# Two-layer transformer trunk: gated linear attention, sparse attention, two MoE blocks

A Trainium2 kernel in Tile, and a series of changes to it. Each change is traced through the code, then its result is given.

The kernel runs two layers over 512 tokens in four row tiles: layer 0 mixes tokens by gated linear attention, layer 1 by compressed and block attention over `order`, and each is followed by a 16-expert MoE with 96 slots per expert and a dense fallback. TensorE multiplies fp16 high and low halves in three products that accumulate in PSUM banks, while ScalarE and VectorE make the halves. Weight units arrive by DMA as fp32 in `wst`, `wsu` or, through `fetch_aside`, `wha` tiles, and `split` turns each into an fp16 pair in a `wha` (three slots) or `whl` (four slots) tile. GpSimd builds one-hot tiles, low halves and masks, and issues the indirect adds of the expert outputs. Tracked reads and writes give the semaphores, a tile's slot is released after its last reader, and `behind` adds issue-order edges.

## The inputs

The reference program's inputs, by name, type and shape:

~~~text
x: float32 [1, 512, 1024]
gla_w_in: float32 [1, 1024, 3088]
gla_w_gate_up: float32 [1, 16, 512]
gla_b_gate: float32 [1, 512]
gla_norm_g: float32 [1, 256]
gla_w_out: float32 [1, 1024, 1024]
nsa_w_in: float32 [1, 1024, 2608]
nsa_w_cmp_k1: float32 [1, 2048, 256]
nsa_w_cmp_k2: float32 [1, 256, 64]
nsa_w_cmp_v1: float32 [1, 2048, 256]
nsa_w_cmp_v2: float32 [1, 256, 64]
nsa_cmp_pe: float32 [1, 32, 64]
nsa_w_out: float32 [1, 1024, 1024]
moe_w_router: float32 [1024, 16]
moe_b_router: float32 [16]
moe_w_gate: float32 [2, 16, 1024, 256]
moe_w_up: float32 [2, 16, 1024, 256]
moe_w_down: float32 [2, 16, 256, 1024]
ln_g: float32 [2, 2, 1024]
ln_b: float32 [2, 2, 1024]
~~~

## The kernel

This version passes the check below. Parts that the changes do not touch are left out, as marked.

~~~python
import math
from contextlib import ExitStack, contextmanager
import concourse.bass as bass
import concourse.tile as tile
from concourse import mybir
from concourse._compat import with_exitstack
from concourse.masks import make_identity
F32 = mybir.dt.float32
F16 = mybir.dt.float16
BF16 = mybir.dt.bfloat16
I32 = mybir.dt.int32
U8 = mybir.dt.uint8
AF = mybir.ActivationFunctionType
OP = mybir.AluOpType
AX = mybir.AxisListType
P = 128
D = 1024
KT = 8
NT = 4
S = 512
WS = 64.0
IWS = 1.0 / WS
ALPHA = 4 ** 0.25
EPS = 1e-5
NE = 16
CAP = 96
SLOTS = NE * CAP
GTOP = 16.0
PUMPS = (5, 5, 5, 5, 5, 5, 5, 5, 5, 5, 5, 5, 5, 8, 5, 4, 5, 5, 5, 5)
HI_BY = 'daeeee'
LO_BY = 'pdp'
OUT_POOL = (0, 1), (1, 1), (2, 1)
PRELUDE = ("r0 r1 o0 t2 r2 oa s2 ob rt rs c0 r3 t3 s3 c1 xb",
           "r0 r1 xa o0 t2 oa s2 r2 rt ob rs c0 r3 t3 s3 c1 xb")
ATTN_FILL = {3: (9, 11, 11, 14), 2: (17, 18, 19, 23), 1: (25, 28, 33), 0: (32,)}
AHEAD = 2
HOT_BY = "ddp"
UNIT_BY = "dddppppppp"
NSA_FIRST = (4, 6, 8, 0)
OTT = 1
REST_AT = (0, 2, 3, 4)
CMP_AT = 4
SPLIT_AT = (5, 6, 8, 11)
SPLIT_BY = 'dddd'
STAGE_AT = 14
AHEAD_AT = 18, 20
WCH = 4
NB = 12
NST = 3
NSU = 4
NHL = dict(l=4, a=3)
RINGS = "aaallll" * 3 + "aaalllll" * 3 + "aaa", "aaallll" * 7
KEEP = 3
HS = 16.0
HINT = mybir.BranchHintType.__args__[0]
NEG = -1e30
class Trunk:
    def __init__(self, ctx, tc, a, out):
        self.ctx, self.tc, self.nc, self.a, self.out = ctx, tc, tc.nc, a, out
        pool = lambda name, bufs, **kw: ctx.enter_context(tc.tile_pool(name=name, bufs=bufs, **kw))
# ... lines 61 to 64 left out
        self.dr = pool("dr", 1, space=bass.MemoryType.DRAM)
        self.ph, self.big, self.na2 = None, None, 0
        self.hl, self.ring, self.unit = dict(l=self.wp), False, 0
        self.queue, self.lazy = [], []
        self.consts()
    @contextmanager
    def phase(self, name, na2=0, **kw):
        old = self.ph, self.big, self.na2
        with self.tc.tile_pool(name=name, bufs=1, reuse_waits="tile", **kw) as p:
            self.ph = p
# ... lines 75 to 78 left out
    def table_of(self, func, after=None):
        with self.behind(after):
            self.nc.scalar.activation(self.tmp([P, 1], F32, "warm", 1), self.identf[:, 0:1], func)
    def later(self, *fns):
        self.queue.extend(fns)
    def pump(self, n=None):
        for _ in range(len(self.queue)):
            self.queue.pop(0)()
        n = len(self.lazy) if n is None else min(n, len(self.lazy))
        for _ in range(n):
            self.lazy.pop(0)()
    def drain(self):
        while self.queue or self.lazy:
            self.pump()
    def const(self, shape, dt, name):
        return self.cst.tile(shape, dt, name=name, tag=name)
    def bank(self, dt=F32):
        return self.ps.tile([P, 512] if dt == F32 else [P, 1024], dt, name="bank", tag="bank")
    def xtile(self, name):
        return self.xp.tile([P, D], F32, name=name, tag="x", bufs=5)
    def A2(self, name="A2"):
        return self.big.tile([P, D], F32, name=name, tag="A2", bufs=self.na2)
    def row(self, name):
        return self.xp.tile([P, D], F32, name=name, tag="T", bufs=5)
    def xt_tile(self, name="xt"):
        return self.xp.tile([P, 2, KT, P], F16, name=name, tag="T", bufs=5)
    def tmp(self, shape, dt, tag, bufs=2):
        return self.ph.tile(shape, dt, name=tag, tag=tag, bufs=bufs)
# ... lines 107 to 113 left out
    def load_small(self, group, pool):
        src = self.a["small_" + group]
        sm = pool.tile(list(src.shape), F32, name="small_" + group, tag="small_" + group)
# ... lines 117 to 121 left out
    def bcast(self, name, row, n, pool=None, tag=None):
        t = (pool or self.cst).tile([P, n], F32, name=tag or name, tag=tag or name)
        self.nc.sync.dma_start(t, bass.AP(tensor=row.tensor, offset=row.offset, ap=[[0, P], [1, n]]))
        return t
    def ln_params(self, i):
        r = []
        for n in ("lng", "lnb"):
            row = self.a[n][i:i + 1]
            t = self.xp.tile([P, D], F32, name=n, tag="ln", bufs=2)
# ... lines 131 to 133 left out
    def fetch(self, src, slot=None, eng=None, spare=False, cuts=1, each=None):
# ... lines 135 to 137 left out
        if spare:
            st = self.wb.tile([P, 2048], F32, name="wsu", tag="wsu", bufs=NSU)
        else:
            st = self.wp.tile([P, 2048], F32, name="wst", tag="wst", bufs=NST)
# ... lines 142 to 147 left out
    def split(self, unit, after=(), eng=None, each=None):
        nc = self.nc
        st, slot = unit
        hl = self.hl[slot].tile([P, 2, 2048], F16, name="wh" + slot, tag="wh" + slot, bufs=NHL[slot])
        with self.behind(*after):
            for c in range(WCH):
                if each:
                    each(c)
                s = slice(c * 2048 // WCH, (c + 1) * 2048 // WCH)
                self.hi_ins = nc.scalar.activation(hl[:, 0, s], st[:, s], AF.Copy, scale=WS)
                if eng is None:
                    nc.vector.scalar_tensor_tensor(hl[:, 1, s], st[:, s], WS, hl[:, 0, s], op0=OP.mult, op1=OP.subtract)
                else:
                    eng.tensor_scalar(st[:, s], st[:, s], WS, 1.0, op0=OP.mult, op1=OP.mult)
                    eng.tensor_sub(hl[:, 1, s], st[:, s], hl[:, 0, s])
        return hl[:, 0], hl[:, 1]
    def fetch_aside(self, src, slot="l"):
        t = self.hl["a"].tile([P, 2, 2048], F16, name="wha", tag="wha", bufs=NHL["a"])
        st = t.rearrange("p i n -> p (i n)").bitcast(F32)
        self.nc.sync.dma_start(st, src)
        return st, slot
    def load_unit(self, src, after=(), slot=None, eng=None, spare=False, cuts=1, by=None):
        return self.split(self.fetch(src, slot, eng, spare, cuts), after, by)
    def fetch_to(self, n):
        for u in range(self.fetched, min(n, 3 * NE)):
            src = self.a["moe"][self.layer, u // 3, u % 3]
            self.st[u] = self.fetch(src, spare=(u - self.base) % (NST + NSU) >= NST)
            self.fetched += 1
    def take(self, n, after=(), eng=None):
        for u in range(self.taken, min(self.taken + n, 3 * NE)):
            self.W[u // 3].append(self.split(self.st.pop(u), after, eng))
            self.taken += 1
            if self.room:
                self.fetch_to(self.taken + NST + NSU)
    def moe_ahead(self, layer, first=()):
        n = len(first)
        self.layer, self.unit, self.ring, self.room = layer, n, True, False
        self.fetched = self.taken = self.base = n
        self.W, self.st = [[] for _ in range(NE)], {}
        self.W[0].extend(first)
        self.fetch_to(n + NST)
    @contextmanager
    def behind(self, *ins):
        with ExitStack() as order:
            for i in ins:
                if i is not None:
                    order.enter_context(self.tc.issue_after(i.ins))
            yield
    def split_small(self, src, n, name, pool):
        nc = self.nc
        scale = WS
        hl = pool.tile([P, 2, n], F16, name=name, tag=name)
        nc.scalar.activation(hl[:, 0], src, AF.Copy, scale=scale)
        nc.vector.scalar_tensor_tensor(hl[:, 1], src, scale, hl[:, 0], op0=OP.mult, op1=OP.subtract)
        return hl
    def hilo(self, hi, lo, src):
        self.hi_ins = self.nc.scalar.activation(hi, src, AF.Copy)
        return self.nc.vector.tensor_sub(lo, src, hi)
    def mm3(self, out, terms, hi, lo):
        nc = self.nc
        n = len(terms)
        for i, (l, r) in enumerate(terms):
            nc.tensor.matmul(out, hi(l), hi(r), start=(i == 0), stop=False)
            nc.tensor.matmul(out, hi(l), lo(r), start=False, stop=False)
            nc.tensor.matmul(out, lo(l), hi(r), start=False, stop=(i == n - 1))
    def proj_stationary(self, w, c0, xT):
        nc = self.nc
        ps = self.bank()
# ... lines 216 to 233 left out
    def transpose_split(self, src, name):
        nc = self.nc
        xt = self.xt_tile(name)
        for half in range(2):
            ps = self.bank()
            for j in range(4):
                k = half * 4 + j
                nc.tensor.transpose(ps[:, j * P:(j + 1) * P], src[:, k * P:(k + 1) * P], self.identf)
            v = ps.rearrange("p (k t) -> p k t", k=4)
            self.split_ins = self.hilo(xt[:, 0, half * 4:half * 4 + 4], xt[:, 1, half * 4:half * 4 + 4], v)
        return [xt[:, 0], xt[:, 1]]
# ... lines 245 to 255 left out
    def ln_stats(self, r, half):
        self.stats_ins = self.nc.vector.bn_stats(self.bn[:, half], r[:, half * 512:half * 512 + 512])
    def layer_norm(self, r, lng, lnb):
        _, mean, z, _ = self.ln_scale()
        return self.ln_final(r, lng, lnb, mean, z)
    def ln_final(self, r, lng, lnb, mean, z):
        V = self.nc.vector
# ... lines 263 to 268 left out
    def ln_scale(self):
        V = self.nc.vector
# ... lines 271 to 280 left out
    def finish_out(self, store):
        nc = self.nc
        V = nc.vector
# ... lines 284 to 345 left out
    def out_proj(self, t, half, post=True, us=(0, 1)):
        nc = self.nc
        w, lng, lnb = self.op
        if half == 0:
            self.r = self.xtile(f"r{t}")
            self.bn = self.tmp([P, 2, 6], F32, "bn", 4)
        r = self.r
        if us[0] == 0:
            self.op_ps = self.bank()
        ps = self.op_ps
        for u in us:
            self.proj_moving(ps[:, u * 256:(u + 1) * 256], w[half * 2 + u], self.oT[t])
        if us[-1] == 0:
            return
        hs = slice(half * 512, half * 512 + 512)
        nc.vector.scalar_tensor_tensor(r[:, hs], ps, IWS / ALPHA, self.x[t][:, hs], op0=OP.mult, op1=OP.add)
        self.ln_stats(r, half)
        if half == 1:
            self.ln_ins = self.layer_norm(r, lng, lnb)
            self.x[t] = r
            if post:
                self.later(lambda: self.finish(t))
    def finish(self, t):
        self.turn(t)
        self.score(t)
    def turn(self, t):
        self.xT[t] = self.transpose_split(self.x[t], f"xt{t}")
        self.turned = self.hi_ins
    def score(self, t):
        nc, xt = self.nc, self.xT[t]
        o = self.bank()[:, :NE]
        for k in range(KT):
            s = slice(k * NE, (k + 1) * NE)
            nc.tensor.matmul(o, xt[0][:, k], self.wr[:, 0, s], start=(k == 0), stop=False)
            nc.tensor.matmul(o, xt[0][:, k], self.wr[:, 1, s], start=False, stop=False)
            nc.tensor.matmul(o, xt[1][:, k], self.wr[:, 0, s], start=False, stop=(k == KT - 1))
        self.scored = nc.scalar.activation(self.rt["rs"][:, t], o, AF.Tanh, scale=0.5 * IWS)
    def gla(self):
        nc, a = self.nc, self.a
        sm = self.small
        W = a["gla_in"]
# ... lines 387 to 394 left out
        xT = [self.ph.tile([P, KT, S], F16, name=f"xT{i}", tag="xT", bufs=2) for i in range(2)]
# ... lines 396 to 438 left out
        B = lambda name: self.big.tile([P, S], F32, name=name, tag="B", bufs=NB)
        c64 = lambda t: t.rearrange("p (c i) -> p c i", i=64)
        pair = lambda t: t.rearrange("p (a b i) -> p a b i", b=2, i=64)
        E, Z = [], []
# ... lines 443 to 448 left out
        def gates():
# ... lines 450 to 460 left out
            for h in range(4):
# ... lines 462 to 465 left out
                d = self.big.tile([P, 16], F32, name=f"dec{h}", tag=f"dec{h}")
# ... lines 467 to 488 left out
            def scores():
                s1, s2 = self.bank(), self.bank()
                for p in range(4):
                    ps_ = slice(p * P, (p + 1) * P)
                    nc.tensor.matmul(s1[:, ps_], kk[:, ps_], q[:, ps_], start=True, stop=True)
                for p in range(4):
                    ps_ = slice(p * P, (p + 1) * P)
                    nc.tensor.matmul(s2[:64, ps_], ken[:, p * P:p * P + 64], q[:, ps_],
                                     start=True, stop=True)
                nc.vector.copy_predicated(t.rearrange("p (a i) -> p a i", a=4), msk_b,
                                          s1.rearrange("p (a i) -> p a i", a=4))
                nc.scalar.copy(t[:64].rearrange("p (a i) -> p a i", a=4)[:, :, 64:],
                               s2[:64].rearrange("p (a i) -> p a i", a=4)[:, :, 64:])
                pt = self.bank()
                for p in range(4):
                    nc.tensor.transpose(pt[:, p * P:(p + 1) * P], kt2[:, p * P:(p + 1) * P], self.identf)
                k2T[h] = B("k2T")
                nc.scalar.copy(k2T[h], pt)
# ... lines 507 to 540 left out
        def heads(p):
            T = lambda shape, dt, tag, bufs: self.big.tile(shape, dt, name=tag, tag=tag, bufs=bufs)
# ... lines 543 to 599 left out
    def moe_consts(self):
# ... lines 601 to 618 left out
        self.yslots = self.dr.tile([SLOTS, D], F32, name="yslots")
# ... lines 620 to 631 left out
    def route_begin(self):
        R = lambda shape, name, dt=F32: self.hl["a"].tile(shape, dt, name="rt_" + name, tag="rt_" + name)
# ... lines 634 to 636 left out
    def route_tiles(self, t0, n):
        V = self.nc.vector
        def T(shape, name, dt=F32):
            full = [P, shape[1] * 3 // n] + shape[2:]
            return self.hl["a"].tile(full, dt, name="rt_" + name, tag="rt_" + name)[:, :shape[1]]
        r = self.rt
        ts = slice(t0, t0 + n)
        bi = T([P, n, NE], "bi")
        V.scalar_tensor_tensor(bi, r["rs"][:, ts], 0.5, self.brh[:, None, :].to_broadcast([P, n, NE]), op0=OP.mult,
                               op1=OP.add)
        gv = bi.rearrange("p t (g e) -> p (t g) e", e=4)
        m4 = 4 * n
        s6 = T([P, m4, 6], "s6")
        V.tensor_add(s6[:, :, 0:2], gv[:, :, 0:4:2], gv[:, :, 1:4:2])
        V.tensor_add(s6[:, :, 2:4], gv[:, :, 0:2], gv[:, :, 2:4])
        V.tensor_add(s6[:, :, 4], gv[:, :, 0], gv[:, :, 3])
        V.tensor_add(s6[:, :, 5], gv[:, :, 1], gv[:, :, 2])
        t1 = T([P, m4], "t1")
        V.tensor_reduce(t1, s6, axis=AX.X, op=OP.max)
        rk = self.grank[:, None, :].to_broadcast([P, n, 4])
        t3 = t1.rearrange("p (t g) -> p t g", t=n)
        m, eq = T([P, n], "m"), T([P, n, 4], "eq")
        V.tensor_reduce(m, t3, axis=AX.X, op=OP.max)
        V.tensor_tensor(eq, t3, m[:, :, None].to_broadcast([P, n, 4]), op=OP.is_ge)
        V.tensor_mul(eq, eq, rk)
        m2, ing = T([P, n], "m2"), r["ing"][:, ts]
        V.tensor_reduce(m2, eq, axis=AX.X, op=OP.max)
        V.tensor_tensor(ing, rk, m2[:, :, None].to_broadcast([P, n, 4]), op=OP.is_equal)
        ge, gt = T([P, m4, 4, 4], "ge", F16), T([P, m4, 4, 4], "gt", F16)
        vi, vj = gv[:, :, :, None].to_broadcast([P, m4, 4, 4]), gv[:, :, None, :].to_broadcast([P, m4, 4, 4])
        V.tensor_tensor(ge, vj, vi, op=OP.is_ge)
        V.tensor_tensor(gt, vj, vi, op=OP.is_gt)
        V.tensor_mul(ge, ge, self.lower[:, None].to_broadcast([P, m4, 4, 4]))
        V.tensor_tensor(gt, gt, ge, op=OP.max)
        cnt = r["cnt"][:, 4 * t0:4 * t0 + m4]
        V.tensor_reduce(cnt, gt, axis=AX.X, op=OP.add)
        ingb = ing.rearrange("p t g -> p (t g)")[:, :, None].to_broadcast([P, m4, 4])
        o = r["o16"][:, ts].rearrange("p t (g e) -> p (t g) e", e=4)
        V.scalar_tensor_tensor(o, cnt, 2.0, ingb, op0=OP.is_lt, op1=OP.mult)
    def route_slots(self, ts, total=False):
        nc = self.nc
        V = nc.vector
# ... lines 679 to 694 left out
    def route(self):
        nc = self.nc
        T = lambda shape, name, dt=F32: self.tmp(shape, dt, "rt_" + name, 1)
        V = nc.vector
# ... lines 699 to 727 left out
        V.tensor_scalar(gw, gw, 1.0 / ALPHA, None, op0=OP.mult)
        gm = self.tmp([P, NT, NE], F32, "rt_gm", 2)
        V.tensor_mul(gm, oh[:, 0], gw[:, 0][:, :, None].to_broadcast([P, NT, NE]))
        g2 = T([P, NT, NE], "g2")
        V.tensor_mul(g2, oh[:, 1], gw[:, 1][:, :, None].to_broadcast([P, NT, NE]))
        V.tensor_add(gm, gm, g2)
        fit = T([P, 1], "fit")
        V.tensor_scalar(fit, cm, float(CAP), None, op0=OP.is_le)
        gs = T([P, NT, NE], "gs")
        V.tensor_scalar(gs, gm, fit, None, op0=OP.mult)
        gh = self.tmp([P, NT, NE, 2], F16, "rt_gh", 1)
        V.tensor_copy(gh[..., 0], gs)
        self.gated = V.tensor_sub(gh[..., 1], gs, gh[..., 0])
        return gi, gh, gm, ci
    def moe(self, layer, xT, ahead=()):
        nc, a = self.nc, self.a
        self.room = True
        self.fetch_to(self.taken + NST + NSU)
        xs = [None] * NT
        def rows(t):
            v = xs[t] = self.tmp([P, 2, D], F16, "xs", NT)
            nc.scalar.activation(v[:, 0], self.x[t], AF.Copy)
            eng = nc.vector if t == self.order[2] else nc.gpsimd
            self.xs_ins = eng.tensor_sub(v[:, 1], self.x[t], v[:, 0])
        XH, part = {}, {}
        def hot(e, ts, eng):
            if ts[0] == self.order[0]:
                part[e] = self.tmp([P, NT, CAP], F16, "ohe", 4), []
            for t in ts:
                eng.tensor_scalar(part[e][0][:, t], self.icap, self.px[:, t, e:e + 1], None, op0=OP.is_equal)
        def collect(e, ts):
            oh, banks = part[e]
            for half in range(2):
                if ts[0] == self.order[0]:
                    banks.append(self.bank())
                for j in range(4):
                    k = half * 4 + j
                    for t in ts:
                        for i in range(2):
                            nc.tensor.matmul(banks[half][:, j * CAP:(j + 1) * CAP], xs[t][:, i, k * P:(k + 1) * P], oh[:, t],
                                             start=(j == 0 and t == self.order[0] and i == 0),
                                             stop=(t == self.order[-1] and i == 1), skip_group_check=True)
                if ts[-1] == self.order[-1]:
                    if half == 0:
                        XH[e] = self.tmp([P, 2, KT, CAP], F16, "xh", 3), oh
                    xh = XH[e][0]
                    v = banks[half][:, :4 * CAP].rearrange("p (k c) -> p k c", k=4)
                    self.hilo(xh[:, 0, half * 4:half * 4 + 4], xh[:, 1, half * 4:half * 4 + 4], v)
        def transposed(e):
            if e >= NE - KEEP:
# ... lines 778 to 783 left out
                nc.scalar.copy(self.ohT[:CAP, e - NE + KEEP], pt[:CAP, :S])
        def dispatch(e):
            if e < NE:
                with self.behind(self.xs_ins):
                    hot(e, self.order, nc.gpsimd)
                collect(e, self.order)
                transposed(e)
        early, last = self.order[:3], self.order[3]
        self.px = self.tmp([P, NT, NE], F32, "rt_px", 2)
        def slots():
            self.route_slots(early)
            for e in range(AHEAD):
                hot(e, early, nc.gpsimd if HOT_BY[e] == "p" else nc.vector)
        def split_second():
            self.take(4 - self.taken, (self.ln_ins,))
        def o0():
            self.out_proj(last, 0)
            self.mark2 = self.stats_ins
        acts = dict(r0=lambda: rows(early[0]), r1=lambda: rows(early[1]), r2=lambda: rows(early[2]), r3=lambda: rows(last),
                    o0=o0, oa=lambda: self.out_proj(last, 1, False, (0,)),
                    ob=lambda: self.out_proj(last, 1, False, (1,)), t2=lambda: self.turn(early[2]),
                    s2=lambda: self.score(early[2]), rt=lambda: self.route_tiles(min(early), 3), rs=slots,
                    c0=lambda: collect(0, early), c1=lambda: collect(1, early),
                    c2=lambda: collect(2, early), t3=lambda: self.turn(last),
                    s3=lambda: self.score(last), xa=lambda: self.take(3 - self.taken), xb=split_second)
        for name in PRELUDE[layer].split():
            acts[name]()
        self.route_tiles(last, 1)
        self.moe_ln = self.ln_params(2 * layer + 1)
        self.route_slots([last], True)
        for e in range(AHEAD):
            hot(e, [last], nc.vector)
        for e in range(AHEAD):
            collect(e, [last])
        gi, gh, gm, ci = self.route()
        self.tc.mark_branch_hint_location(f"dense{layer}", HINT, [mybir.EngineType.PE])
        first, part_e = [], {}
        def up(e):
            wg, wu, _ = self.W[e]
            xh, oh = XH.pop(e)
            hp = self.bank()
            for i, w in enumerate((wg, wu)):
                for fb in range(2):
                    o = hp[:, (2 * i + fb) * CAP:(2 * i + fb + 1) * CAP]
                    for k in range(KT):
                        s = slice(k * 256 + fb * P, k * 256 + fb * P + P)
                        nc.tensor.matmul(o, w[0][:, s], xh[:, 0, k], start=(k == 0), stop=False)
                        nc.tensor.matmul(o, w[1][:, s], xh[:, 0, k], start=False, stop=False)
                        nc.tensor.matmul(o, w[0][:, s], xh[:, 1, k], start=False, stop=(k == KT - 1))
            o = hp[:CAP, 4 * CAP:4 * CAP + 2]
            for t in range(NT):
                nc.tensor.matmul(o, oh[:, t], gh[:, t, e], start=(t == 0), stop=(t == NT - 1))
            g = self.tmp([P, 3], F32, "gslot", 2)
            gs = g[:CAP, 0:1]
            sg = self.tmp([P, 2 * CAP], F32, "sg", 2)
            sg_ins = nc.scalar.activation(sg, hp[:, :2 * CAP], AF.Silu, scale=IWS)
            h = self.tmp([P, 2 * CAP], F32, "h", 2)
            self.h_ins = nc.vector.scalar_tensor_tensor(h, hp[:, 2 * CAP:4 * CAP], HS * IWS, sg, op0=OP.mult, op1=OP.mult)
            hh = self.tmp([P, 2, 2, CAP], F16, "hh", 2)
            self.hilo(hh[:, 0], hh[:, 1], h.rearrange("p (f c) -> p f c", f=2))
            nc.scalar.activation(g[:CAP, 1:3], o, AF.Copy, scale=IWS / HS, accum_out=gs)
            part_e[e] = hh, gs
            return sg_ins
        def down(e):
            wd = self.W[e][2]
            hh, gs = part_e.pop(e)
            if e >= NE - KEEP:
                yh = self.row("yh").bitcast(F16).rearrange("p (i d) -> p i d", i=2)
                self.yh.append(yh)
            else:
                y = self.row("y")
            for n in range(2):
                py = self.bank()
                for fb in range(2):
                    s = slice(fb * D + n * 512, fb * D + n * 512 + 512)
                    nc.tensor.matmul(py[:CAP], hh[:, 0, fb], wd[0][:, s], start=(fb == 0), stop=False)
                    nc.tensor.matmul(py[:CAP], hh[:, 0, fb], wd[1][:, s], start=False, stop=False)
                    nc.tensor.matmul(py[:CAP], hh[:, 1, fb], wd[0][:, s], start=False, stop=(fb == 1))
                ns = slice(n * 512, (n + 1) * 512)
                if e >= NE - KEEP:
                    nc.scalar.activation(yh[:CAP, 0, ns], py[:CAP], AF.Copy, scale=gs)
                    nc.vector.scalar_tensor_tensor(yh[:CAP, 1, ns], py[:CAP], gs, yh[:CAP, 0, ns], op0=OP.mult,
                                                   op1=OP.subtract)
                else:
                    nc.scalar.activation(y[:CAP, ns], py[:CAP], AF.Copy, scale=gs)
            if e < NE - KEEP:
                nc.scalar.dma_start(self.yslots[e * CAP:(e + 1) * CAP, :], y[:CAP])
            if e == NE - KEEP - 1:
                for c, t in ((0, 0), (0, 1), (1, 0), (0, 2), (1, 1), (0, 3), (1, 2), (1, 3)):
                    j = c * NT + t
                    nc.gpsimd.indirect_dma_start(
                        out=self.x[t], out_offset=None, in_=self.yslots[:],
                        in_offset=bass.IndirectOffsetOnAxis(ap=gi[:, j:j + 1], axis=0), compute_op=OP.add)
        for e in range(NE):
            sg_ins = up(e)
            if e == 0:
                self.take(6 - self.taken, (self.h_ins,))
                self.dense_moe(layer, xT, gm, ci)
            if e + 2 >= AHEAD:
                dispatch(e + 2)
            self.take(3, () if e else (sg_ins,))
            if e == NE - 2:
                first = [self.load_unit(src, slot="l") for src in ahead]
                self.ring = False
                continue
            if e == NE - 1:
                down(NE - 2)
            down(e)
        return first
    def dense_moe(self, layer, xT, gm, ci):
        nc, tc, a = self.nc, self.tc, self.a
        load = nc.values_load(ci[0:1, 0:1], min_val=0, max_val=2 * S)
        with tc.If(load > CAP, label=f"dense{layer}"):
            dm = self.tmp([P, NT, NE], F32, "rt_dm", 1)
            nc.vector.tensor_scalar(dm, gm, IWS / HS, None, op0=OP.mult)
            with tc.For_i(0, NE, 1) as e:
                buf = self.row("dw")
                st, hl = buf[:, :512], buf[:, 512:].bitcast(F16).rearrange("p (i n) -> p i n", i=2)
                def load_piece(i, c):
                    src = a["moe"][layer, bass.ds(e, 1), i].rearrange("o p f -> (o p) f")
                    nc.sync.dma_start(st, src[:, c * 512:(c + 1) * 512])
                    nc.scalar.activation(hl[:, 0], st, AF.Copy, scale=WS)
                    nc.vector.scalar_tensor_tensor(hl[:, 1], st, WS, hl[:, 0], op0=OP.mult, op1=OP.subtract)
                    return hl[:, 0], hl[:, 1]
                def product(out, lhs, rhs, start, stop):
                    nc.tensor.matmul(out, lhs[0], rhs[0], start=start, stop=False)
                    nc.tensor.matmul(out, lhs[0], rhs[1], start=False, stop=False)
                    nc.tensor.matmul(out, lhs[1], rhs[0], start=False, stop=stop)
                banks = [self.bank() for _ in range(NT)]
                gu = []
                for i in range(2):
                    b = banks[2 * i:2 * i + 2]
                    for c in range(4):
                        w = load_piece(i, c)
                        for f in range(2):
                            for t in range(NT):
                                o = b[f][:, t * P:(t + 1) * P]
                                for k in range(2):
                                    s = slice(k * 256 + f * P, k * 256 + f * P + P)
                                    x = [xT[t][u][:, c * 2 + k] for u in range(2)]
                                    product(o, [v[:, s] for v in w], x, c == k == t == 0,
                                            (c, k, t) == (3, 1, NT - 1))
                    gu.append(b)
                sg = self.tmp([P, 2, KT, CAP], F16, "xh", 3).rearrange("p i k c -> p (i k c)")[:, :2 * S].bitcast(F32)
                hh = self.xtile("dhh").bitcast(F16).rearrange("p (i f s) -> p i f s", i=2, f=2)
                for f in range(2):
                    nc.scalar.activation(sg, gu[0][f], AF.Silu, scale=IWS)
                    nc.vector.scalar_tensor_tensor(sg, gu[1][f], HS * IWS, sg, op0=OP.mult, op1=OP.mult)
                    self.hilo(hh[:, 0, f], hh[:, 1, f], sg)
                for n in range(2):
                    py = banks
                    for f in range(2):
                        w = load_piece(2, f * 2 + n)
                        for t in range(NT):
                            ts = slice(t * P, (t + 1) * P)
                            product(py[t], [hh[:, u, f, ts] for u in range(2)], w, f == 0, f == 1)
                    for t in range(NT):
                        v = self.x[t][:, n * 512:(n + 1) * 512]
                        nc.vector.scalar_tensor_tensor(v, py[t], dm[:, t, bass.ds(e, 1)], v, op0=OP.mult, op1=OP.add)
    def nsa_consts(self):
        nc = self.nc
        T = lambda shape, name, dt=BF16: self.tmp(shape, dt, name, 1)
# ... lines 946 to 979 left out
    def nsa(self, first):
# ... lines 981 to 983 left out
        T = lambda shape, name, dt=F16, bufs=1: self.tmp(shape, dt, name, bufs)
        PT = lambda shape, name, dt=F16: base.tile(shape, dt, name=name, tag=name, bufs=1)
# ... lines 986 to 993 left out
    def nsa_proj(self, first, PT):
        nc, a = self.nc, self.a
        pool = self.ph
        T = lambda shape, name, dt=F16, bufs=1: pool.tile(shape, dt, name=name, tag=name, bufs=bufs)
        sm = self.small
        W = a["nsa_in"]
# ... lines 1000 to 1004 left out
        V = [[PT([P, 4, 129], f"V{b}{t}") for t in range(NT)] for b in range(2)]
        VF = [[PT([P, 4, 65], f"VF{b}{t}", F32) for t in range(NT - 1)] for b in range(2)]
# ... lines 1007 to 1009 left out
        PE = lambda shape, name, dt=F16: pool.tile(shape, dt, name=name, tag="pe", bufs=4)
# ... lines 1011 to 1140 left out
        QT = {}
# ... lines 1142 to 1163 left out
        def maxima(g):
# ... lines 1165 to 1207 left out
            else:
                waiting.append(rest)
        steps = [("c", "k"), ("k", 0), ("k", 1), ("q", 0)]
        evacs = {"c": evac_c, "k": evac_k, "v": evac_v, "q": evac_q}
# ... lines 1212 to 1267 left out
        def v1(tp):
            project("v", 1, ws[7], tp)
        def cv(b):
            compress("v", b, ws[8 + b])
        rest = lambda: v1(0), lambda: v1(1), lambda: cv(0), lambda: cv(1)
        return (kcA, kcB, vc, kA, kB, V, VF, qA, qB, gate), rest
    def nsa_attn(self, T, pool, early, rest, kcA, kcB, vc, kA, kB, V, VF, qA, qB, gate):
# ... lines 1275 to 1277 left out
        qb = lambda g, t: qB[g][:70, t]
        def split(hi, lo, src, ps=None, share=False):
            i = cnt[0]
            cnt[0] += 1
            how = HI_BY[i % len(HI_BY)]
            if how == "e" and ps is not None:
                self.exp_ins = nc.scalar.activation(hi, ps, AF.Exp)
            elif how in "ea":
                nc.scalar.activation(hi, src, AF.Copy)
            else:
                nc.vector.tensor_copy(hi, src)
            if share and ps is not None and LO_BY[i % len(LO_BY)] == "p":
                nc.gpsimd.tensor_sub(lo, src, hi)
            else:
                nc.vector.tensor_sub(lo, src, hi)
        def cmp_scores(t):
            cs = self.bank()
            nc.tensor.matmul(cs.rearrange("p (h q) -> p h q", h=4), self.identb,
                             self.cmt[:, t][:, None, :].to_broadcast([P, 4, P]), start=True, stop=False,
                             skip_group_check=True)
            for g in range(4):
                gs = slice(g * 32, (g + 1) * 32)
                nc.tensor.matmul(cs[gs], kcA[:, gs], qa(g, t), start=False, stop=False, skip_group_check=True,
                                 tile_position=(0, g * 32))
                nc.tensor.matmul(cs[gs], kcB[:70, gs], qb(g, t), start=False, stop=(g == 3), skip_group_check=True,
                                 tile_position=(0, g * 32))
            pc = T([P, S], "pf", F32, 3)
            nc.scalar.activation(pc, cs, AF.Exp)
            pch = T([P, 2, S], "pch", F16, 2)
            split(pch[:, 0], pch[:, 1], pc)
            return pch
        def scores(t, g, b):
            ph = self.wp.tile([P, 4, 2, S], F16, name="ph", tag="wst", bufs=NST)
            for j in range(t, -1, -1):
                st = self.bank()
                js = slice(j * P, (j + 1) * P)
                nc.tensor.matmul(st, kA[b][:, g, js], qa(g, t), start=True, stop=False)
                nc.tensor.matmul(st, kB[b][:70, g, js], qb(g, t), start=False, stop=True)
                exact = j == t < NT - 1
                pf = ph[:, j].rearrange("p i q -> p (i q)").bitcast(F32) if exact else T([P, S], "pf", F32, 3)
                self.exp_ins = nc.scalar.activation(pf, st, AF.Exp)
                if j == t:
                    v = pf.rearrange("p (h q) -> p h q", h=4)
                    nc.gpsimd.affine_select(v, v, pattern=[[0, 4], [1, P]], compare_op=OP.is_ge, fill=0.0,
                                            base=0, channel_multiplier=-1)
                if not exact:
                    split(ph[:, j, 0], ph[:, j, 1], pf, None if j == t else st, t == NT - 1)
            return ph
        def pv(t, g, b, ph):
            ob = self.bank()
            for h in range(4):
                hs = slice(h * P, (h + 1) * P)
                o0 = ob[:, h * 65:(h + 1) * 65]
                exact = t < NT - 1
                if exact:
                    pf = ph[:, t].rearrange("p i q -> p (i q)").bitcast(F32)
                    nc.tensor.matmul(o0, pf[:, hs], VF[b][t][:, g], start=True, stop=(t == 0))
                last = t if exact else t + 1
                for j in range(last):
                    nc.tensor.matmul(o0, ph[:, j, 0, hs], V[b][j][:, g, 0:65], start=(j == 0 and not exact), stop=False)
                    nc.tensor.matmul(o0[:, :64], ph[:, j, 0, hs], V[b][j][:, g, 65:129], start=False, stop=False)
                    nc.tensor.matmul(o0, ph[:, j, 1, hs], V[b][j][:, g, 0:65], start=False, stop=(j == last - 1))
            return ob
        def cmp_pv(g, pch):
            gs = slice(g * 32, (g + 1) * 32)
            ob = self.bank()
            for h in range(4):
                hs = slice(h * P, (h + 1) * P)
                o0 = ob[:, h * 65:(h + 1) * 65]
                nc.tensor.matmul(o0, pch[gs, 0, hs], vc[gs, 0:65], start=True, stop=False, tile_position=(g * 32, 0))
                nc.tensor.matmul(o0[:, :64], pch[gs, 0, hs], vc[gs, 65:129], start=False, stop=False,
                                 tile_position=(g * 32, 0))
                nc.tensor.matmul(o0, pch[gs, 1, hs], vc[gs, 0:65], start=False, stop=True, tile_position=(g * 32, 0))
            return ob
        def combine(t, g, i, ob, o, first):
            cf = T([P, 4], "ocf", F32, 4)
            den = ob[:, 64:260:65]
# ... lines 1355 to 1361 left out
            cb = cf[:, :, None].to_broadcast([P, 4, 64])
            if first:
                nc.vector.tensor_mul(og, v, cb)
            else:
                tt = T([P, 4, 64], "ott", F32, OTT)
                nc.vector.tensor_mul(tt, v, cb)
                (nc.gpsimd if t else nc.vector).tensor_add(og, og, tt)
        order = [(3, g, b) for b in range(2) for g in range(4)]
        order += [(t, g, b) for t in (2, 1, 0) for g in range(4) for b in range(2)]
        pch, o, ph = {}, {}, {}
        def begin(i):
            if i < len(order):
                t, g, b = order[i]
                if g == 0 and b == 0:
                    if t < 3:
                        pch[t] = cmp_scores(t)
                    o[t] = self.row("o")
                ph[i] = scores(t, g, b)
        fill, moe_first = [], []
        begin(0)
        begin(1)
        for i, (t, g, b) in enumerate(order):
            begin(i + 2)
            if i in REST_AT:
                for j in range(REST_AT.count(i)):
                    rest[0]()
                    rest = rest[1:]
            if t < 3 and b == 0:
                combine(t, g, 0, cmp_pv(g, pch[t]), o[t], True)
            combine(t, g, 1 + b, pv(t, g, b, ph.pop(i)), o[t], t == 3 and b == 0)
            self.pump()
            if i == REST_AT[-1]:
                self.drain()
                ph_, self.ph = self.ph, pool
                early.close()
                self.hl["a"] = self.ctx.enter_context(self.tc.tile_pool(name="wa1", bufs=1, side="right",
                                                                        reuse_waits="tile"))
                self.ph = ph_
                self.out_proj_begin([], *self.ln_params(2))
                units = [self.fetch_aside(self.a["nsa_out"][u]) for u in range(3)]
            if i in SPLIT_AT:
                by = SPLIT_BY[SPLIT_AT.index(i)]
                self.op[0].append(self.split(units.pop(0), (), nc.gpsimd if by == "p" else None))
                if i == SPLIT_AT[0]:
                    units.append(self.fetch_aside(self.a["nsa_out"][3]))
            if i == STAGE_AT:
                units = [self.fetch_aside(self.a["moe"][1, 0, u], "a") for u in range(2)]
            if i in AHEAD_AT:
                moe_first.append(self.split(units.pop(0)))
            if i == CMP_AT:
                pch[3] = cmp_scores(3)
            if i == 7:
                for h in range(4):
                    combine(3, h, 0, cmp_pv(h, pch[3]), o[3], False)
            for f in [f for f in fill if f[0] <= i]:
                fill.remove(f)
                f[1]()
            if i == len(order) - 3:
                self.moe_ahead(1, moe_first)
            if g == 3 and b == 1:
                def tr(t=t):
                    self.oT[t] = self.transpose_split(o[t], f"oT{t}")
                at = ATTN_FILL[t]
                fill.append((at[0], tr))
                if t:
                    fill.append((at[1], lambda t=t: self.out_proj(t, 0)))
                    fill.append((at[2], lambda t=t: self.out_proj(t, 1, False)))
                if t > 1:
                    fill.append((at[3], lambda t=t: self.finish(t)))
        self.table_of(AF.Silu, self.exp_ins)
        for _, f in fill:
            f()
            self.pump()
        self.order = [3, 2, 1, 0]
SMALL = {
    "gla": [("gl", 128), ("gbg", 4)],
    "base": [("wr", 128), ("pe", 16), ("rc", 64), ("rs", 64), ("cc", 16), ("cs", 16)],
    "ng": [("ng", 384)],
    "nsa": [("w2k", 128), ("w2v", 128)],
}
@with_exitstack
def trunk_kernel(ctx: ExitStack, tc: tile.TileContext, a, out, stage=99):
    nc = tc.nc
    m = Trunk(ctx, tc, a, out)
    for layer in range(2):
        if layer == 0:
            with m.phase("gla", 8):
                with m.phase("glap"):
                    g = m.gla()
                m.load_x_rows()
                m.clear_last()
                wa = tc.tile_pool(name="wa0", bufs=1, side="right", reuse_waits="tile")
                m.hl["a"] = wa.__enter__()
                with m.phase("glao"):
                    m.out_proj_begin([m.load_unit(a["gla_out"][u]) for u in range(4)], *m.ln_params(0))
                    m.gla_out(*g)
        else:
            if stage < 2:
                break
            with m.phase("nsa"):
                m.nsa(first)
        if stage >= 2 * layer + 1:
            with tc.tile_pool(name=f"wb{layer}", bufs=1, reuse_waits="tile") as m.wb, m.phase(f"moe{layer}"):
# ... lines 1465 to 1468 left out
    def store(t, h):
        nc.sync.dma_start(out[t * P:(t + 1) * P, h * 512:h * 512 + 512], m.x[t][:, h * 512:h * 512 + 512])
# ... lines 1471 to 1476 left out
def layout(inputs):
    import numpy as np
    f = {k: np.ascontiguousarray(np.asarray(v)) for k, v in inputs.items()}
    def units(w):
        n = w.shape[1] // 256
        return np.ascontiguousarray(w.reshape(KT, P, n, 256).transpose(2, 1, 0, 3).reshape(n, P, 2048))
    def rows(w):
        return np.ascontiguousarray(w.reshape(-1, P, w.shape[1]).transpose(1, 0, 2).reshape(P, -1))
# ... lines 1485 to 1491 left out
    ce = np.tile(np.append(np.arange(31) * 16 + 31, 0), 4).astype(np.float32)
# ... lines 1493 to 1519 left out
def kernel(**inputs):
# ... lines 1521 to 1524 left out
    aps = {n: nc.dram_tensor(n, v.shape, mybir.dt.from_np(v.dtype), kind="ExternalInput").ap() for n, v in arrays.items()}
    out = nc.dram_tensor("out", (S, D), F32, kind="ExternalOutput").ap()
# ... lines 1527 to 1531 left out
~~~

## The check

Each version is built for the chip and then run in the instruction-level simulator with its race detector on. The run must end, and the outputs must be finite and agree with the reference within bounds. A version can fail by a data race (a PSUM bank conflict among them), a semaphore race, a deadlock, NaN or inf, wrong values, a read of memory that it has not written, or a refusal by the build. The simulator fills memory that was never written with NaN and refuses most reads of bytes that still belong to an earlier tile. Tile gives a tile its slot at its first write; tiles of one tag take their slots in the order in which the code first writes them, while other ready work may be reordered; a deadlock over slots is found when the kernel is built.

## Change 1, to the kernel above

~~~diff
--- before.py
+++ after.py
@@ -43,7 +43,7 @@
 SPLIT_AT = (5, 6, 8, 11)
 SPLIT_BY = 'dddd'
 STAGE_AT = 14
-AHEAD_AT = 18, 20
+AHEAD_AT = 29
 WCH = 4
 NB = 12
 NST = 3
@@ -179,12 +179,10 @@
             self.taken += 1
             if self.room:
                 self.fetch_to(self.taken + NST + NSU)
-    def moe_ahead(self, layer, first=()):
-        n = len(first)
+    def moe_ahead(self, layer, n=0):
         self.layer, self.unit, self.ring, self.room = layer, n, True, False
         self.fetched = self.taken = self.base = n
         self.W, self.st = [[] for _ in range(NE)], {}
-        self.W[0].extend(first)
         self.fetch_to(n + NST)
     @contextmanager
     def behind(self, *ins):
@@ -816,10 +814,10 @@
         for e in range(AHEAD):
             collect(e, [last])
         gi, gh, gm, ci = self.route()
-        self.tc.mark_branch_hint_location(f"dense{layer}", HINT, [mybir.EngineType.PE])
-        first, part_e = [], {}
-        def up(e):
-            wg, wu, _ = self.W[e]
+        self.take(6 - self.taken, (self.gated,))
+        first = []
+        for e in range(NE):
+            wg, wu, wd = self.W[e]
             xh, oh = XH.pop(e)
             hp = self.bank()
             for i, w in enumerate((wg, wu)):
@@ -838,15 +836,20 @@
             sg = self.tmp([P, 2 * CAP], F32, "sg", 2)
             sg_ins = nc.scalar.activation(sg, hp[:, :2 * CAP], AF.Silu, scale=IWS)
             h = self.tmp([P, 2 * CAP], F32, "h", 2)
-            self.h_ins = nc.vector.scalar_tensor_tensor(h, hp[:, 2 * CAP:4 * CAP], HS * IWS, sg, op0=OP.mult, op1=OP.mult)
+            nc.vector.scalar_tensor_tensor(h, hp[:, 2 * CAP:4 * CAP], HS * IWS, sg, op0=OP.mult, op1=OP.mult)
             hh = self.tmp([P, 2, 2, CAP], F16, "hh", 2)
-            self.hilo(hh[:, 0], hh[:, 1], h.rearrange("p (f c) -> p f c", f=2))
+            h3 = h.rearrange("p (f c) -> p f c", f=2)
+            hh_ins = self.hilo(hh[:, 0], hh[:, 1], h3)
             nc.scalar.activation(g[:CAP, 1:3], o, AF.Copy, scale=IWS / HS, accum_out=gs)
-            part_e[e] = hh, gs
-            return sg_ins
-        def down(e):
-            wd = self.W[e][2]
-            hh, gs = part_e.pop(e)
+            if e == 0:
+                self.dense_moe(layer, xT, gm, ci)
+            if e + 2 >= AHEAD:
+                dispatch(e + 2)
+            self.take(2, () if e else (sg_ins,))
+            self.take(1, () if e else (sg_ins,))
+            if e == NE - 2:
+                first = [self.load_unit(src, slot="l") for src in ahead]
+                self.ring = False
             if e >= NE - KEEP:
                 yh = self.row("yh").bitcast(F16).rearrange("p (i d) -> p i d", i=2)
                 self.yh.append(yh)
@@ -874,26 +877,11 @@
                     nc.gpsimd.indirect_dma_start(
                         out=self.x[t], out_offset=None, in_=self.yslots[:],
                         in_offset=bass.IndirectOffsetOnAxis(ap=gi[:, j:j + 1], axis=0), compute_op=OP.add)
-        for e in range(NE):
-            sg_ins = up(e)
-            if e == 0:
-                self.take(6 - self.taken, (self.h_ins,))
-                self.dense_moe(layer, xT, gm, ci)
-            if e + 2 >= AHEAD:
-                dispatch(e + 2)
-            self.take(3, () if e else (sg_ins,))
-            if e == NE - 2:
-                first = [self.load_unit(src, slot="l") for src in ahead]
-                self.ring = False
-                continue
-            if e == NE - 1:
-                down(NE - 2)
-            down(e)
         return first
     def dense_moe(self, layer, xT, gm, ci):
         nc, tc, a = self.nc, self.tc, self.a
         load = nc.values_load(ci[0:1, 0:1], min_val=0, max_val=2 * S)
-        with tc.If(load > CAP, label=f"dense{layer}"):
+        with tc.If(load > CAP, preferred_fallthrough_block=False):
             dm = self.tmp([P, NT, NE], F32, "rt_dm", 1)
             nc.vector.tensor_scalar(dm, gm, IWS / HS, None, op0=OP.mult)
             with tc.For_i(0, NE, 1) as e:
@@ -1377,7 +1365,7 @@
                         pch[t] = cmp_scores(t)
                     o[t] = self.row("o")
                 ph[i] = scores(t, g, b)
-        fill, moe_first = [], []
+        fill = []
         begin(0)
         begin(1)
         for i, (t, g, b) in enumerate(order):
@@ -1406,8 +1394,6 @@
                     units.append(self.fetch_aside(self.a["nsa_out"][3]))
             if i == STAGE_AT:
                 units = [self.fetch_aside(self.a["moe"][1, 0, u], "a") for u in range(2)]
-            if i in AHEAD_AT:
-                moe_first.append(self.split(units.pop(0)))
             if i == CMP_AT:
                 pch[3] = cmp_scores(3)
             if i == 7:
@@ -1417,7 +1403,9 @@
                 fill.remove(f)
                 f[1]()
             if i == len(order) - 3:
-                self.moe_ahead(1, moe_first)
+                self.moe_ahead(1, len(units))
+            if i == AHEAD_AT:
+                self.W[0].append(self.split(units.pop(0)))
             if g == 3 and b == 1:
                 def tr(t=t):
                     self.oT[t] = self.transpose_split(o[t], f"oT{t}")
@@ -1430,8 +1418,11 @@
                     fill.append((at[3], lambda t=t: self.finish(t)))
         self.table_of(AF.Silu, self.exp_ins)
         for _, f in fill:
+            if units:
+                self.W[0].append(self.split(units.pop(0)))
             f()
             self.pump()
+        assert not units
         self.order = [3, 2, 1, 0]
 SMALL = {
     "gla": [("gl", 128), ("gbg", 4)],
~~~

The change splits the two staged layer-1 units at `i == 29` and in the final fill loop, brings the units taken to six behind `self.gated`, and folds `up` and `down` into one loop. Two things are to be checked: whether every late split finds a `wha` slot while staged units still hold theirs, and whether each `take` before an expert's down product reuses only `wh` slots that can be released.

`STAGE_AT = 14` stages two units in tag `wha`, which has three slots (`a=3`). The four earlier tiles of that tag are read by the splits at steps 5, 6, 8 and 11. At step 29 `self.moe_ahead(1, len(units))` resets `W` with n = 2, then unit 0's split writes the free third slot. After the loop `fill` holds two entries, keyed 33 and 32: unit 1 is split before the first, into the slot that unit 0's staging tile has left, and `if units:` passes over the second. Each split finds a slot.

`self.take(6 - self.taken, (self.gated,))` completes `W[0]` and `W[1]`; expert e then takes units 3e + 6 to 3e + 8. For its `wh` slot a split waits for earlier tiles of its tag. A gate or up unit is read by matmuls that need no later unit; a down unit v is read after `hh`, which needs v − 2 and v − 1. No reader of a held slot needs a later split, so the down product written below the takes still runs and releases its slot.

Verdict: it passes the check.

Result: the version passed the check.

## Change 2, to the kernel above

~~~diff
--- before.py
+++ after.py
@@ -746,9 +746,9 @@
         xs = [None] * NT
         def rows(t):
             v = xs[t] = self.tmp([P, 2, D], F16, "xs", NT)
-            nc.scalar.activation(v[:, 0], self.x[t], AF.Copy)
-            eng = nc.vector if t == self.order[2] else nc.gpsimd
-            self.xs_ins = eng.tensor_sub(v[:, 1], self.x[t], v[:, 0])
+            with self.behind(self.turned if t == self.order[3] else None):
+                nc.scalar.activation(v[:, 0], self.x[t], AF.Copy)
+            self.xs_ins = nc.gpsimd.tensor_sub(v[:, 1], self.x[t], v[:, 0])
         XH, part = {}, {}
         def hot(e, ts, eng):
             if ts[0] == self.order[0]:
@@ -795,7 +795,9 @@
             for e in range(AHEAD):
                 hot(e, early, nc.gpsimd if HOT_BY[e] == "p" else nc.vector)
         def split_second():
-            self.take(4 - self.taken, (self.ln_ins,))
+            if not layer:
+                self.take(1, (self.mark2,))
+            self.take((4 if layer else 5) - self.taken, (self.ln_ins,))
         def o0():
             self.out_proj(last, 0)
             self.mark2 = self.stats_ins
@@ -805,7 +807,7 @@
                     s2=lambda: self.score(early[2]), rt=lambda: self.route_tiles(min(early), 3), rs=slots,
                     c0=lambda: collect(0, early), c1=lambda: collect(1, early),
                     c2=lambda: collect(2, early), t3=lambda: self.turn(last),
-                    s3=lambda: self.score(last), xa=lambda: self.take(3 - self.taken), xb=split_second)
+                    s3=lambda: self.score(last), xa=lambda: self.take(2), xb=split_second)
         for name in PRELUDE[layer].split():
             acts[name]()
         self.route_tiles(last, 1)
@@ -817,6 +819,7 @@
             collect(e, [last])
         gi, gh, gm, ci = self.route()
         self.tc.mark_branch_hint_location(f"dense{layer}", HINT, [mybir.EngineType.PE])
+        self.take(6 - self.taken, (self.gated,))
         first, part_e = [], {}
         def up(e):
             wg, wu, _ = self.W[e]
@@ -838,7 +841,7 @@
             sg = self.tmp([P, 2 * CAP], F32, "sg", 2)
             sg_ins = nc.scalar.activation(sg, hp[:, :2 * CAP], AF.Silu, scale=IWS)
             h = self.tmp([P, 2 * CAP], F32, "h", 2)
-            self.h_ins = nc.vector.scalar_tensor_tensor(h, hp[:, 2 * CAP:4 * CAP], HS * IWS, sg, op0=OP.mult, op1=OP.mult)
+            nc.vector.scalar_tensor_tensor(h, hp[:, 2 * CAP:4 * CAP], HS * IWS, sg, op0=OP.mult, op1=OP.mult)
             hh = self.tmp([P, 2, 2, CAP], F16, "hh", 2)
             self.hilo(hh[:, 0], hh[:, 1], h.rearrange("p (f c) -> p f c", f=2))
             nc.scalar.activation(g[:CAP, 1:3], o, AF.Copy, scale=IWS / HS, accum_out=gs)
@@ -877,7 +880,6 @@
         for e in range(NE):
             sg_ins = up(e)
             if e == 0:
-                self.take(6 - self.taken, (self.h_ins,))
                 self.dense_moe(layer, xT, gm, ci)
             if e + 2 >= AHEAD:
                 dispatch(e + 2)
~~~

The change alters how many units `xa`, `split_second` and a new `take` behind `self.gated` split, puts all `rows` subtractions on GpSimd, and orders the last copy behind `self.turned`. Two things are to be checked: whether `out_proj(last, ...)` can release the `whl` slot for `xa`'s second split without waiting on that split, and whether `self.turned` at `r3` names an instruction already traced.

In layer 1 `self.taken` is 2 at `xa`, so `self.take(2)` splits units 2 and 3, and the letters `aaallll` put unit 3 in `whl`. That tag's four slots hold the output-projection units in `self.op[0]`. Row tiles 3, 2 and 1 were projected inside `nsa_attn`; the last reader of `w[0]` is `out_proj(last, 0)`, written after `xa`. Its matmuls need tile 0's `self.oT[t]`, `w[0]` and `w[1]`, and no MoE unit. They are ready while unit 3's split waits, so the slot of `w[0]` comes free and the split proceeds. `xb` then takes 4 − 4 = 0 units.

`turn` sets `self.turned` to the ScalarE copy of its transpose. Both `PRELUDE` strings place `t2` before `r3` and `t3` after it, so at `r3` the name stands for the traced copy of row tile `self.order[2]`. That copy reads nothing of `xs`, so the edge points backward only. In layer 0 `o0` and `ob` precede `xb`, so `self.mark2` and `self.ln_ins` exist as well.

Verdict: it passes the check.

Result: the version passed the check.

## Change 3, to the kernel above

~~~diff
--- before.py
+++ after.py
@@ -43,7 +43,7 @@
 SPLIT_AT = (5, 6, 8, 11)
 SPLIT_BY = 'dddd'
 STAGE_AT = 14
-AHEAD_AT = 18, 20
+AHEAD_AT = 29
 WCH = 4
 NB = 12
 NST = 3
@@ -179,12 +179,10 @@
             self.taken += 1
             if self.room:
                 self.fetch_to(self.taken + NST + NSU)
-    def moe_ahead(self, layer, first=()):
-        n = len(first)
+    def moe_ahead(self, layer, n=0):
         self.layer, self.unit, self.ring, self.room = layer, n, True, False
         self.fetched = self.taken = self.base = n
         self.W, self.st = [[] for _ in range(NE)], {}
-        self.W[0].extend(first)
         self.fetch_to(n + NST)
     @contextmanager
     def behind(self, *ins):
@@ -1313,30 +1311,23 @@
                 js = slice(j * P, (j + 1) * P)
                 nc.tensor.matmul(st, kA[b][:, g, js], qa(g, t), start=True, stop=False)
                 nc.tensor.matmul(st, kB[b][:70, g, js], qb(g, t), start=False, stop=True)
-                exact = j == t < NT - 1
-                pf = ph[:, j].rearrange("p i q -> p (i q)").bitcast(F32) if exact else T([P, S], "pf", F32, 3)
+                pf = T([P, S], "pf", F32, 3)
                 self.exp_ins = nc.scalar.activation(pf, st, AF.Exp)
                 if j == t:
                     v = pf.rearrange("p (h q) -> p h q", h=4)
                     nc.gpsimd.affine_select(v, v, pattern=[[0, 4], [1, P]], compare_op=OP.is_ge, fill=0.0,
                                             base=0, channel_multiplier=-1)
-                if not exact:
-                    split(ph[:, j, 0], ph[:, j, 1], pf, None if j == t else st, t == NT - 1)
+                split(ph[:, j, 0], ph[:, j, 1], pf, None if j == t else st)
             return ph
         def pv(t, g, b, ph):
             ob = self.bank()
             for h in range(4):
                 hs = slice(h * P, (h + 1) * P)
                 o0 = ob[:, h * 65:(h + 1) * 65]
-                exact = t < NT - 1
-                if exact:
-                    pf = ph[:, t].rearrange("p i q -> p (i q)").bitcast(F32)
-                    nc.tensor.matmul(o0, pf[:, hs], VF[b][t][:, g], start=True, stop=(t == 0))
-                last = t if exact else t + 1
-                for j in range(last):
-                    nc.tensor.matmul(o0, ph[:, j, 0, hs], V[b][j][:, g, 0:65], start=(j == 0 and not exact), stop=False)
+                for j in range(t + 1):
+                    nc.tensor.matmul(o0, ph[:, j, 0, hs], V[b][j][:, g, 0:65], start=(j == 0), stop=False)
                     nc.tensor.matmul(o0[:, :64], ph[:, j, 0, hs], V[b][j][:, g, 65:129], start=False, stop=False)
-                    nc.tensor.matmul(o0, ph[:, j, 1, hs], V[b][j][:, g, 0:65], start=False, stop=(j == last - 1))
+                    nc.tensor.matmul(o0, ph[:, j, 1, hs], V[b][j][:, g, 0:65], start=False, stop=(j == t))
             return ob
         def cmp_pv(g, pch):
             gs = slice(g * 32, (g + 1) * 32)
@@ -1377,7 +1368,7 @@
                         pch[t] = cmp_scores(t)
                     o[t] = self.row("o")
                 ph[i] = scores(t, g, b)
-        fill, moe_first = [], []
+        fill = []
         begin(0)
         begin(1)
         for i, (t, g, b) in enumerate(order):
@@ -1406,8 +1397,6 @@
                     units.append(self.fetch_aside(self.a["nsa_out"][3]))
             if i == STAGE_AT:
                 units = [self.fetch_aside(self.a["moe"][1, 0, u], "a") for u in range(2)]
-            if i in AHEAD_AT:
-                moe_first.append(self.split(units.pop(0)))
             if i == CMP_AT:
                 pch[3] = cmp_scores(3)
             if i == 7:
@@ -1417,7 +1406,9 @@
                 fill.remove(f)
                 f[1]()
             if i == len(order) - 3:
-                self.moe_ahead(1, moe_first)
+                self.moe_ahead(1, len(units))
+            if i == AHEAD_AT:
+                self.W[0].append(self.split(units.pop(0)))
             if g == 3 and b == 1:
                 def tr(t=t):
                     self.oT[t] = self.transpose_split(o[t], f"oT{t}")
@@ -1430,8 +1421,11 @@
                     fill.append((at[3], lambda t=t: self.finish(t)))
         self.table_of(AF.Silu, self.exp_ins)
         for _, f in fill:
+            if units:
+                self.W[0].append(self.split(units.pop(0)))
             f()
             self.pump()
+        assert not units
         self.order = [3, 2, 1, 0]
 SMALL = {
     "gla": [("gl", 128), ("gbg", 4)],
~~~

The change drops the fp32 diagonal path through `VF`, so all attention blocks use fp16 halves, and splits the staged units at step 29 and in the fill loop. Two things are to be checked: whether `pv` with `ph` and `V` halves alone keeps the diagonal blocks within bounds, and whether the late splits find `wha` slots and fill `W[0]` in order after `moe_ahead` resets it.

For `j == t` the call passes `None` as `ps`, so `split` reads `pf` after `affine_select` has zeroed keys later than the query. Within the normal range of fp16 `hi` keeps 11 significant bits and `lo` about the next 11; the three products drop only lo·lo, about 2^-22 of a term. `den = ob[:, 64:260:65]` is summed from the same rounded weights as the numerator. Query tile 3 already takes its diagonal this way. `start=(j == 0)` clears a bank's written bits but not its data (the Trainium skill, "PSUM — Partial Sum Buffer"), and heads run in turn, so finished heads survive. The diagonals keep the precision of the other blocks.

Two staged units hold two of three `wha` slots. At step 29 `moe_ahead` resets `W` with n = 2, and only then is unit 0 split, into the third slot. After the loop, entries keyed 33 and 32 remain in `fill`; unit 1 is split before the first, in the slot unit 0's staging tile left. `W[0]` holds units 0 and 1 before `take` appends unit 2.

Verdict: it passes the check.

Result: the version passed the check.

## Change 4, to the kernel above

~~~diff
--- before.py
+++ after.py
@@ -43,7 +43,7 @@
 SPLIT_AT = (5, 6, 8, 11)
 SPLIT_BY = 'dddd'
 STAGE_AT = 14
-AHEAD_AT = 18, 20
+AHEAD_AT = 29
 WCH = 4
 NB = 12
 NST = 3
@@ -179,12 +179,10 @@
             self.taken += 1
             if self.room:
                 self.fetch_to(self.taken + NST + NSU)
-    def moe_ahead(self, layer, first=()):
-        n = len(first)
+    def moe_ahead(self, layer, n=0):
         self.layer, self.unit, self.ring, self.room = layer, n, True, False
         self.fetched = self.taken = self.base = n
         self.W, self.st = [[] for _ in range(NE)], {}
-        self.W[0].extend(first)
         self.fetch_to(n + NST)
     @contextmanager
     def behind(self, *ins):
@@ -1377,7 +1375,7 @@
                         pch[t] = cmp_scores(t)
                     o[t] = self.row("o")
                 ph[i] = scores(t, g, b)
-        fill, moe_first = [], []
+        fill = []
         begin(0)
         begin(1)
         for i, (t, g, b) in enumerate(order):
@@ -1405,9 +1403,7 @@
                 if i == SPLIT_AT[0]:
                     units.append(self.fetch_aside(self.a["nsa_out"][3]))
             if i == STAGE_AT:
-                units = [self.fetch_aside(self.a["moe"][1, 0, u], "a") for u in range(2)]
-            if i in AHEAD_AT:
-                moe_first.append(self.split(units.pop(0)))
+                units = [self.fetch_aside(self.a["moe"][1, 0, u], "a") for u in range(3)]
             if i == CMP_AT:
                 pch[3] = cmp_scores(3)
             if i == 7:
@@ -1417,7 +1413,9 @@
                 fill.remove(f)
                 f[1]()
             if i == len(order) - 3:
-                self.moe_ahead(1, moe_first)
+                self.moe_ahead(1, len(units))
+            if i == AHEAD_AT:
+                self.W[0].append(self.split(units.pop(0)))
             if g == 3 and b == 1:
                 def tr(t=t):
                     self.oT[t] = self.transpose_split(o[t], f"oT{t}")
@@ -1430,8 +1428,10 @@
                     fill.append((at[3], lambda t=t: self.finish(t)))
         self.table_of(AF.Silu, self.exp_ins)
         for _, f in fill:
+            self.W[0].append(self.split(units.pop(0)))
             f()
             self.pump()
+        assert not units
         self.order = [3, 2, 1, 0]
 SMALL = {
     "gla": [("gl", 128), ("gbg", 4)],
~~~

The change stages three layer-1 units instead of two and splits them later, one at step 29 and one before each remaining fill entry. Two things are to be checked: whether the split at step 29 can get a `wha` slot while three staged units occupy that tag, and whether the entries left in `fill` match the units left for `units.pop(0)`.

At step 14 three `fetch_aside` calls write three tiles of tag `wha`, and `NHL = dict(l=4, a=3)` gives that tag three slots. The four earlier tiles, from `nsa_out`, are read by step 11, so the staged units get all three. Their slot argument is `"a"`, so `split` asks for its result under `tag="wh" + slot`, again `wha`: a fourth tile.

At step 29 unit 0's first `nc.scalar.activation(hl[:, 0, s], st[:, s], AF.Copy, scale=WS)` needs that fourth slot. Unit 0's staging slot is released only after the four chunks of this same split have read it. Units 1 and 2 are read by the splits in the closing loop, whose own `wha` tiles come after unit 0's in tag order. Three slots are held, and none can be released before the waiting write.

The second place holds: entries keyed 33 and 32 remain in `fill`, two for the two units left. But the tiles in `W[0]` are never written, so expert 0 cannot start and the build stops in a deadlock.

Verdict: it deadlocks.

Result: the version deadlocked.

~~~text
DeadlockException: Deadlock detected!
Tile wha_12237 (needed by I-12238, InstActivation from kernel.py::157) is waiting for a slot of tag 'wha' (without tag= or offset=, a tile's tag is its name) of pool 'wa1' (bufs=3); all of that tag's slots are held by wha_11375, wha_11377, wha_11379.
Tile wsu_13630 (needed by I-13631, InstDMACopy from kernel.py::146) is waiting for a slot of tag 'wsu' (without tag= or offset=, a tile's tag is its name) of pool 'wb1' (bufs=4); all of that tag's slots are held by wsu_12395, wsu_12397, wsu_12399, wsu_12401.
Tile ohe_14019 (needed by I-14020, InstTensorScalarPtr from kernel.py::755) is waiting for a slot of tag 'ohe' (without tag= or offset=, a tile's tag is its name) of pool 'moe1' (bufs=4); all of that tag's slots are held by ohe_12608, ohe_12612, ohe_13545, ohe_13782.
[cut]
~~~

## Change 5, to the kernel above

~~~diff
--- before.py
+++ after.py
@@ -43,7 +43,7 @@
 SPLIT_AT = (5, 6, 8, 11)
 SPLIT_BY = 'dddd'
 STAGE_AT = 14
-AHEAD_AT = 18, 20
+AHEAD_AT = 18, 20, 23
 WCH = 4
 NB = 12
 NST = 3
@@ -1405,7 +1405,7 @@
                 if i == SPLIT_AT[0]:
                     units.append(self.fetch_aside(self.a["nsa_out"][3]))
             if i == STAGE_AT:
-                units = [self.fetch_aside(self.a["moe"][1, 0, u], "a") for u in range(2)]
+                units = [self.fetch_aside(self.a["moe"][1, 0, u], "a") for u in range(3)]
             if i in AHEAD_AT:
                 moe_first.append(self.split(units.pop(0)))
             if i == CMP_AT:
@@ -1421,6 +1421,7 @@
             if g == 3 and b == 1:
                 def tr(t=t):
                     self.oT[t] = self.transpose_split(o[t], f"oT{t}")
+                    self.ot_ins = self.hi_ins
                 at = ATTN_FILL[t]
                 fill.append((at[0], tr))
                 if t:
~~~

The change stages three layer-1 units instead of two, splits the third at step 23, and records `self.ot_ins` after each output transpose. Two things are to be checked: whether the split at step 18 can get a `wha` slot while three staged units occupy that tag, and whether `moe_ahead` with three units leaves `taken`, `base` and the slot ring consistent for later `take` calls.

`fetch_aside` takes its staging tile from tag `wha` whatever its slot argument, and `NHL = dict(l=4, a=3)` gives the tag three slots. By step 11 the four `nsa_out` tiles are read, so the three calls at step 14 occupy all three slots. With slot `"a"` the result of `split` carries tag `wha` too.

At step 18 the first chunk's `nc.scalar.activation(hl[:, 0, s], st[:, s], AF.Copy, scale=WS)` is the first write of a fourth tile. The first slot opens only when this split's four chunks have read unit 0's staging tile. The second and third open after the splits of steps 20 and 23, whose results are first written after this one in the same tag. Needed slots are four, present are three, and each release lies behind the waiting write.

`moe_ahead` itself is consistent: `fetched`, `taken` and `base` become 3, `self.take(3 - self.taken)` takes none, and unit 3 is the first `l` of `aaallll`. `self.ot_ins` only records an instruction. The build never gets past the circle at step 18.

Verdict: it deadlocks.

Result: the version deadlocked.

~~~text
DeadlockException: Deadlock detected!
Tile wha_11629 (needed by I-11630, InstActivation from kernel.py::157) is waiting for a slot of tag 'wha' (without tag= or offset=, a tile's tag is its name) of pool 'wa1' (bufs=3); all of that tag's slots are held by wha_11375, wha_11377, wha_11379.
Tile wsu_13630 (needed by I-13631, InstDMACopy from kernel.py::146) is waiting for a slot of tag 'wsu' (without tag= or offset=, a tile's tag is its name) of pool 'wb1' (bufs=4); all of that tag's slots are held by wsu_12395, wsu_12397, wsu_12399, wsu_12401.
Tile ohe_14019 (needed by I-14020, InstTensorScalarPtr from kernel.py::757) is waiting for a slot of tag 'ohe' (without tag= or offset=, a tile's tag is its name) of pool 'moe1' (bufs=4); all of that tag's slots are held by ohe_12608, ohe_12612, ohe_13545, ohe_13782.
[cut]
~~~
